# A change to a kernel

A Trainium2 kernel in Tile. Each change is traced through the code before it is run; then its result is given, and at the end why.

## The inputs

From the reference program:

~~~python
D_MODEL = 2048
BATCH = 1
SEQ = 512
DEPTH = 1
N_BRANCH = 4
BRANCH_W = 1024
POOL_W = BRANCH_W
POOL_WINDOWS = (2, 4, 8, 16)
POOL_GROUPS = len(POOL_WINDOWS)
POOL_GW = POOL_W // POOL_GROUPS
SGU_W = BRANCH_W
SGU_HEADS = 8
SGU_HD = SGU_W // SGU_HEADS
CHUNK = 128
N_Q_HEADS = 16
N_KV_HEADS = 2
Q_PER_KV = N_Q_HEADS // N_KV_HEADS
HEAD_DIM = 64
ATTN_W = N_Q_HEADS * HEAD_DIM
KV_W = N_KV_HEADS * HEAD_DIM
WINDOW = 128
BLOCK = 128
NUM_BUCKETS = 32
MAX_DISTANCE = 128
CONV_W = BRANCH_W
CONV_K = 31
ALPHA = (2 * DEPTH) ** 0.25
BETA = (8 * DEPTH) ** -0.25
LN_EPS = 1e-5
IN_SPLITS = (POOL_W, POOL_W,
             SGU_W, SGU_W, SGU_W,
             ATTN_W, KV_W, KV_W, ATTN_W,
             2 * CONV_W, CONV_W,
             N_BRANCH * D_MODEL)
D_IN = sum(IN_SPLITS)
SPLIT_POINTS = [int(p) for p in np.cumsum(IN_SPLITS)[:-1]]
kernel_name = "hybrid_pool_sgu_swa_conv_gated_deepnorm"
_drawn_inputs = setup_inputs
def setup_inputs(seed: int = 0) -> dict:
    key = jax.random.key(seed)
    ks = jax.random.split(key, 20)
    nrm = lambda k, shape: jax.random.normal(k, shape, dtype=jnp.float32)
    return {
        "x": nrm(ks[0], (BATCH, SEQ, D_MODEL)),
        "w_in": nrm(ks[1], (DEPTH, D_MODEL, D_IN)) * D_MODEL ** -0.5,
        "pool_w": nrm(ks[2], (DEPTH, POOL_GROUPS, POOL_GW, POOL_GW)) * POOL_GW ** -0.5,
        "pool_scale": 1.0 + 0.1 * nrm(ks[3], (DEPTH, POOL_W)),
        "sgu_ln_g": 1.0 + 0.1 * nrm(ks[4], (DEPTH, SGU_W)),
        "sgu_ln_b": 0.1 * nrm(ks[5], (DEPTH, SGU_W)),
        "sgu_w": nrm(ks[6], (DEPTH, SGU_HEADS, CHUNK, CHUNK)) * 0.5 * CHUNK ** -0.5,
        "sgu_b": 1.0 + 0.1 * nrm(ks[7], (DEPTH, SGU_HEADS, CHUNK)),
        "attn_sinks": 0.5 * nrm(ks[8], (DEPTH, N_Q_HEADS)),
        "rel_bias": 0.5 * nrm(ks[9], (NUM_BUCKETS, N_Q_HEADS)),
        "conv_w": nrm(ks[10], (DEPTH, CONV_K, CONV_W)) * CONV_K ** -0.5,
        "conv_b": 0.02 * nrm(ks[11], (DEPTH, CONV_W)),
        "conv_ln_g": 1.0 + 0.1 * nrm(ks[12], (DEPTH, CONV_W)),
        "conv_ln_b": 0.1 * nrm(ks[13], (DEPTH, CONV_W)),
        "w_branch": nrm(ks[14], (DEPTH, N_BRANCH, BRANCH_W, D_MODEL)) * BRANCH_W ** -0.5 * BETA,
        "w_out": nrm(ks[15], (DEPTH, D_MODEL, D_MODEL)) * D_MODEL ** -0.5 * BETA,
        "ln_g": 1.0 + 0.1 * nrm(ks[16], (DEPTH, D_MODEL)),
        "ln_b": 0.1 * nrm(ks[17], (DEPTH, D_MODEL)),
    }
def setup_inputs(seed=0):
    import zlib
    import numpy as np
    out = dict(_drawn_inputs(seed))
    spreads = {}
    factors = {'pool_scale': 7.227,
     'sgu_ln_g': 24.379,
     'sgu_ln_b': 23.122,
     'sgu_b': 6.051,
     'attn_sinks': 64.0,
     'rel_bias': 8.0,
     'conv_b': 8.0,
     'conv_ln_g': 8.0,
     'conv_ln_b': 8.0}
    for name, (base, spread) in spreads.items():
        noise = np.random.default_rng([zlib.crc32(name.encode()), seed]).standard_normal(out[name].shape)
        drawn = base * np.exp(spread * noise) if base else spread * noise
        out[name] = __import__('jax').numpy.asarray(drawn.astype(out[name].dtype))
    for name, factor in factors.items():
        out[name] = (out[name] * factor).astype(out[name].dtype)
    return out
~~~

## The kernel

This version passes the check below. Parts that the changes do not touch are left out, as marked.

~~~python
from collections import deque
from contextlib import ExitStack
import numpy as np
import concourse.bass as bass
import concourse.tile as tile
from concourse import mybir
from concourse.masks import make_identity
from concourse._compat import with_exitstack
F32 = mybir.dt.float32
F32R = mybir.dt.float32r
AF = mybir.ActivationFunctionType
ALU = mybir.AluOpType
AX = mybir.AxisListType
P = 128
S = 512
D = 2048
KT = D // P
W = 1024
WT = W // P
NB = S // P
NQ = 16
HD = 64
CK = 31
PAD = CK - 1
WINDOWS = (2, 4, 8, 16)
ALPHA = 2.0 ** 0.25
EPS = 1e-5
MASKED = -1e30
CH = 1024
AHEAD = 2
ORDER = (1, 0, 3, 2)
SIDE = 1728
QW = 1024
HELD = ("val", "gate", "bg", "ag", "dg")
PIECES = (
    [("val", None), ("gate", None), ("v", None)]
    + [("g", i) for i in range(8)]
    + [("bg", None), ("ag", None), ("dg", None)]
)
QUADS = len(PIECES)
HT = KT // 2
TILES = (
    [(n, j) for n in ("a", "u") for j in range(WT)]
    + [("k", 0), ("vv", 0)]
    + [(n, j) for j in range(WT) for n in ("q", "cg")]
)
SLOT = {t: n for n, t in enumerate(TILES)}
@with_exitstack
def kernel_body(
    ctx: ExitStack,
    tc: tile.TileContext,
    xt: bass.AP,
    x: bass.AP,
    wq: bass.AP,
    wt: bass.AP,
    wb: bass.AP,
    wo: bass.AP,
    poolw: bass.AP,
    pcol: bass.AP,
    sgu_g: bass.AP,
    sgu_bt: bass.AP,
    sgu_bias: bass.AP,
    sguw: bass.AP,
    relb: bass.AP,
    sinks: bass.AP,
    onehot: bass.AP,
    invc: bass.AP,
    ln_g: bass.AP,
    ln_b: bass.AP,
    out: bass.AP,
):
    nc = tc.nc
    V, A, G, T = nc.vector, nc.scalar, nc.gpsimd, nc.tensor
    misc = ctx.enter_context(tc.tile_pool(name="misc", bufs=1))
    small = ctx.enter_context(tc.tile_pool(name="small", bufs=2))
    const = ctx.enter_context(tc.tile_pool(name="const", bufs=1))
    stream = ctx.enter_context(tc.tile_pool(name="stream", bufs=3))
    dram = ctx.enter_context(tc.tile_pool(name="dram", bufs=1, space=bass.MemoryType.DRAM))
    xH = const.tile([P, 4, HT, 2 * P], F32R, name="xH")
    xL = const.tile([P, 4, HT, 2 * P], F32R, name="xL")
    col = misc.tile([P, WT * CK + 4 * WT], F32, name="col")
    ones = misc.tile([P, P], F32, name="ones")
    ident = misc.tile([P, P], F32, name="ident")
    epst = misc.tile([P, 1], F32, name="epst")
    sink = misc.tile([P, NQ], F32, name="sink")
    edge = misc.tile([P, len(WINDOWS) * 16], F32, name="edge")
    flat = [t.rearrange("p a k s -> p (a k s)").rearrange("p (d s) -> p d s", s=S) for t in (xH, xL)]
    def cw(j, k):
        return col[:, j * CK + k:j * CK + k + 1]
    def vec(i, j):
        o = WT * CK + i * WT + j
        return col[:, o:o + 1]
    pools = {}
    def bank():
        if "pairs" in pools:
            return pair()[:, 0]
        return pools["psum"].tile([P, S], F32, name="ps", tag="ps")
    def half(name, bufs=None):
        bufs = bufs or (4 if name == "t" else 2)
        return pools["tmp"].tile([P, S], F32, name=name, tag=name, bufs=bufs)
    def split(src, hi, lo):
        A.copy(out=hi, in_=src)
        V.tensor_tensor(out=lo, in0=src, in1=hi.bitcast(F32), op=ALU.subtract)
    def chunk(tag):
        pool = stream if tag == "ra" else pools["quad"]
        return pool.tile([P, CH], F32, name=tag, tag=tag, bufs=4)
    def load_raw(ap):
        n = ap.shape[-1]
        raw = chunk("ra")
        nc.sync.dma_start(out=raw[:, :n], in_=ap)
        return raw[:, :n]
    def split_new(raw):
        n = raw.shape[-1]
        hi = stream.tile([P, CH], F32R, name="hi", tag="hi")
        lo = stream.tile([P, CH], F32R, name="lo", tag="lo")
        split(raw, hi[:, :n], lo[:, :n])
        return hi, lo
    def load_split(ap):
        return split_new(load_raw(ap))
    def mm3(ps, aH, aL, bH, bL, start, stop):
        T.matmul(ps, lhsT=aH, rhs=bH, start=start, stop=False)
        T.matmul(ps, lhsT=aH, rhs=bL, start=False, stop=False)
        T.matmul(ps, lhsT=aL, rhs=bH, start=False, stop=stop)
    bg = deque()
    pace = [0]
    def drain(n=None):
        n = len(bg) if n is None else n
        while n > 0 and bg:
            f = bg.popleft()
            n -= 1
            if f is None:
                break
            f()
    def flush():
        while bg:
            drain()
    plan = []
    def do(f, *a):
        plan.append((None, lambda: f(*a)))
    def task(prep, f):
        plan.append((prep, f))
    def mm(ap, f):
        task(lambda: load_split(ap), f)
    def run():
        todo = [prep for prep, _ in plan if prep is not None]
        ready = deque()
        nxt = 0
        for prep, f in plan:
            if prep is None:
                f()
                continue
            while nxt < len(todo) and sum(max(len(r) // 2, 1) for r in ready) <= AHEAD:
                ready.append(todo[nxt]())
                nxt += 1
            drain(pace[0])
            f(*ready.popleft())
    def xmov(t, kt):
        return t[:, kt // HT:4:2, kt % HT]
    box = {}
    def open_box(name, j):
        if "pairs" in pools:
            p = pair()
            box[name, j], box[name, j + 1] = p[:, 0], p[:, 1]
        else:
            box[name, j] = bank()
    def half_tile(name, j, c, hi, lo, ks=range(8)):
        if (name, j) not in box:
            open_box(name, j)
        for k in ks:
            kt = c * 8 + k
            s_ = slice(k * P, (k + 1) * P)
            mm3(box[name, j].rearrange("p (a b) -> p a b", a=2), hi[:, s_], lo[:, s_],
                xmov(xH, kt), xmov(xL, kt), kt == 0, kt == KT - 1)
    def proj(name, j, mid=()):
        for c in range(2):
            mm(wt[SLOT[name, j], c], lambda hi, lo, c=c: half_tile(name, j, c, hi, lo))
            if c == 0:
                for h in mid:
                    do(h)
    kept = {}
    def bring_kept(name, j, place=None):
        if place is None:
            place = pools["tmp"].tile([P, CH], F32, name="tr", tag="tr", bufs=4)
        r = kept[name, j] = place.rearrange("p (t c) -> p t c", t=NB)
        nc.sync.dma_start(out=r, in_=hD[HELD.index(name), :, :, j * P:(j + 2) * P].rearrange("t p c -> p t c"))
    def turn_kept(name, j):
        r = kept.pop((name, j))
        for i in range(2):
            if "psum" in pools or i == 0:
                open_box(name, j + i)
            for t in range(NB):
                T.transpose(out=box[name, j + i][:, t * P:(t + 1) * P], in_=r[:, t, i * P:(i + 1) * P],
                            identity=ident)
    def put_y(i, j, src):
        nc.gpsimd.dma_start(out=yD[i, j], in_=src)
    opened = []
    def enter(name, space=None):
        p = tc.tile_pool(name=name, bufs=1) if space is None else tc.tile_pool(name=name, bufs=8, space=space)
        opened.append(p)
        return p.__enter__()
    def leave(at=-1):
        opened.pop(at).__exit__(None, None, None)
    G.memset(ones, 1.0)
    G.memset(epst, EPS)
    warm = small.tile([P, 3], F32, name="mv", tag="mv")
    A.copy(out=warm[:, 0:1], in_=epst)
    make_identity(nc, ident)
    etop = dram.tile([NQ, 384], F32, name="etop")
    etab = dram.tile([NQ, P, 384], F32, name="etab")
    vD = dram.tile([NB, P, W], F32, name="vD")
    gD = dram.tile([len(ORDER), NB, P, D], F32, name="gD")
    hD = dram.tile([len(HELD), NB, P, W], F32, name="hD")
    mD = dram.tile([len(WINDOWS), P, 2, S], F32, name="mD")
    yD = dram.tile([len(ORDER), WT, P, S], F32, name="yD")
    q = {}
    xs = {}
    side = deque()
    SUMS = ("S2", "s3", "s4")
    def enter_q():
        p = pools["quad"] = enter("quad")
        q["H"] = p.tile([P, len(SUMS), HT, 2 * P], F32R, name="sH")
        q["L"] = p.tile([P, len(SUMS), HT, 2 * P], F32R, name="sL")
        q["n"] = 0
        for n, a in enumerate(("x11", "x12", "s1", "x22")):
            q[a] = (xH[:, n], xL[:, n])
        for n, a in enumerate(SUMS):
            q[a] = (q["H"][:, n], q["L"][:, n])
    def pair():
        n = q["n"] % 4
        q["n"] += 1
        return pools["pairs"].tile([P, 2, S], F32, name=f"pr{n}", tag=f"pr{n}", bufs=1)
    def wide(name):
        return pools["quad"].tile([P, 2, S], F32, name=name, tag="o", bufs=4)
    def load_x(n, h):
        t = xs[n, h] = chunk("rc") if n < 2 else wide("o").rearrange("p a b -> p (a b)")
        return t
    def xcalc(dst, a, b_, op, h):
        V.tensor_tensor(out=xs[dst, h], in0=xs[a, h], in1=xs[b_, h], op=op)
    def xsplit(n, ops, h, part=slice(0, CH)):
        hi, lo = (t[:, 4 * h:4 * h + 4].rearrange("p k s -> p (k s)")[:, part] for t in ops)
        split(xs[n, h][:, part], hi, lo)
    def plain(n, h, part=slice(0, CH)):
        xsplit(n, (xH[:, n], xL[:, n]), h, part)
    PLACE = {"11": "ra", "22": "rc", "21": "rc"}
    TAKES = {"p1": "11", "p5": "11", "m6": "11", "p3": "22", "m7": "22", "p2": "21", "p4": "11"}
    ADDS = {"p1": "12", "p5": "22", "m6": "21", "p3": "12"}
    raw = {}
    def block(n, role, c):
        return wq[n, ("11", "12", "21", "22").index(role), c]
    def fetch(n, role, c):
        if n < QUADS:
            t = raw[n, role, c] = chunk(PLACE[role])
            nc.sync.dma_start(out=t, in_=block(n, role, c))
    def prep_of(n, prod, c):
        def prep():
            if n == 0 and side:
                side.popleft()()
            if n == 0 and prod == "p1":
                fetch(0, "11", c)
            if n == 0 and prod == "p5":
                fetch(0, "22", c)
            if n == 0 and prod == "p5" and c == 0:
                for h in range(2):
                    xsplit(3, q["s1"], h)
            t = raw[n, TAKES[prod], c]
            made = split_new(t)
            if prod in ADDS:
                nc.gpsimd.dma_start(out=t, in_=block(n, ADDS[prod], c), accum_op=ALU.add)
            if prod == "m7":
                fetch(n, "21", c)
            if prod == "p2":
                fetch(n + 1, "22", c)
            if prod == "p4":
                fetch(n + 1, "11", c)
            if n == QUADS - 1 and prod == "p4":
                back(c)
            return made
        return prep
    def back(c):
        h = c % 2
        if c < 2:
            xs[2, h] = chunk("rc")
            nc.sync.dma_start(out=xs[2, h], in_=xt[2, h])
        else:
            plain(2, h)
    AOP = {"p1": "x11", "p5": "s1", "m6": "S2", "p2": "x12", "m7": "s3", "p3": "s4", "p4": "x22"}
    def use_of(n, prod, c):
        def f(hi, lo):
            if c == 0:
                q["ps"] = pair()
            ps = q["ps"]
            aH, aL = q[AOP[prod]]
            for k in range(2):
                kt = 2 * c + k
                ks = slice(k * S, (k + 1) * S)
                for t in range(2):
                    ts_ = slice(t * P, (t + 1) * P)
                    mm3(ps[:, t], aH[:, kt, ts_], aL[:, kt, ts_], hi[:, ks], lo[:, ks], kt == 0, kt == HT - 1)
        return f
    def spill(n, t, th, ch):
        ts_, cs = slice(2 * th, 2 * th + 2), slice(ch * S, (ch + 1) * S)
        name, i = PIECES[n]
        if name == "v":
            d = vD[ts_, :, cs]
        elif name == "g":
            A.activation(out=t, in_=t, func=AF.Sigmoid)
            i, hq = divmod(i, 2)
            d = gD[i, ts_, :, hq * QW + ch * S:hq * QW + (ch + 1) * S]
        else:
            d = hD[HELD.index(name), ts_, :, cs]
        nc.scalar.dma_start(out=d.rearrange("t p c -> p t c"), in_=t)
    def quad(n, between=None):
        def prod(name, f):
            for c in range(4):
                task(prep_of(n, name, c), use_of(n, name, c))
            do(lambda: f(q["ps"]))
        def tt(out, a, b_, op):
            V.tensor_tensor(out=out, in0=a, in1=b_, op=op)
        def p1(ps):
            q["P"] = wide("o")
            A.copy(out=q["P"], in_=ps)
        def p5(ps):
            q["p5"] = ps
        def m6(ps):
            v2 = q["V"] = wide("o")
            d = q["d"] = wide("o")
            tt(v2, ps, q["P"], ALU.add)
            tt(d, q["p5"], v2, ALU.subtract)
        def p3(ps):
            t = wide("o")
            tt(t, ps, q["d"], ALU.add)
            spill(n, t, 0, 1)
        def m7(ps):
            tt(q["V"], ps, q["V"], ALU.add)
            tt(q["d"], q["d"], ps, ALU.subtract)
            spill(n, q["d"], 1, 1)
        def p2(ps):
            tt(q["P"], ps, q["P"], ALU.add)
            spill(n, q["P"], 0, 0)
        def p4(ps):
            tt(q["V"], ps, q["V"], ALU.add)
            spill(n, q["V"], 1, 0)
        for name, f in (("p1", p1), ("p5", p5), ("m6", m6), ("p3", p3), ("m7", m7), ("p2", p2), ("p4", p4)):
            prod(name, f)
            for step in (between or {}).get(name, ()):
                do(*step)
    dd = {}
    def enter_d():
        p = enter("poolD")
        dd["x"] = p.tile([P, WT, PAD + S], F32, name="glu")
        dd["y"] = p.tile([P, WT, S], F32, name="conv")
        p.tile([P, 272], F32, name="pad")
        G.memset(dd["x"][:, :, 0:PAD], 0.0)
    def conv(j, k):
        src = dd["x"][:, j, k:k + S]
        y = dd["y"][:, j]
        if k == 0:
            V.tensor_scalar(out=y, in0=src, scalar1=cw(j, 0), scalar2=vec(0, j),
                            op0=ALU.mult, op1=ALU.add)
        else:
            V.scalar_tensor_tensor(out=y, in0=src, scalar=cw(j, k), in1=y,
                                   op0=ALU.mult, op1=ALU.add)
    def hold_a(j):
        A.copy(out=dd["x"][:, j, PAD:], in_=box["a", j])
    def pool_mix():
        room = dd["y"].rearrange("p a b -> p (a b)")
        wins = [room[:, i * 1056:(i + 1) * 1056].rearrange("p (a b) -> p a b", a=2) for i in range(2)]
        add = lambda o, x0, x1, op: bg.append(lambda: V.tensor_tensor(out=o, in0=x0, in1=x1, op=op))
        for g in range(len(WINDOWS)):
            xx = dd["x"][:, 2 * g:2 * g + 2, PAD - 16:]
            cur = xx
# ... lines 372 to 378 left out
            bg.append(lambda g=g, cur=cur, xx=xx: V.scalar_tensor_tensor(
                out=xx[:, :, 32:], in0=cur[:, :, 32:], scalar=1.0 / WINDOWS[g], in1=xx[:, :, 32:],
                op0=ALU.mult, op1=ALU.subtract))
            add(xx[:, :, 16:32], w0, xx[:, :, 16:32], ALU.subtract)
        bg.append(None)
        for g in range(len(WINDOWS)):
            bg.append(lambda g=g: nc.sync.dma_start(out=mD[g], in_=dd["x"][:, 2 * g:2 * g + 2, PAD:]))
    def bring_glu(j):
        bring_kept("val", j, dd["y"][:, j:j + 2].rearrange("p a b -> p (a b)"))
        bring_kept("gate", j, dd["x"][:, j:j + 2].rearrange("p a b -> p (a b)")[:, :CH])
    def turn_glu(j):
        turn_kept("val", j)
        turn_kept("gate", j)
        V.memset(dd["x"][:, j:j + 2, 0:PAD], 0.0)
        fin_glu(j)
        fin_glu(j + 1)
    def fin_glu(j):
        t = dd["x"][:, j, PAD:]
        A.activation(out=t, in_=box["gate", j], func=AF.Sigmoid)
        V.tensor_tensor(out=t, in0=box["val", j], in1=t, op=ALU.mult)
        if j % 2:
            for k in range(CK):
                for jj in (j - 1, j):
                    bg.append(lambda jj=jj, k=k: conv(jj, k))
    def conv_norm():
        y = dd["y"]
        scr = [dd["x"][:, i, 0:S] for i in range(4)]
        tot, mu, sq, rs = scr
        add = lambda o, a, c: V.tensor_tensor(out=o, in0=a, in1=c, op=ALU.add)
        bg.append(lambda: add(tot, y[:, 0], y[:, 1]))
        for j in range(2, WT):
            bg.append(lambda j=j: add(tot, tot, y[:, j]))
        bg.extend([None, None])
        def mean():
            ps = bank()
            T.matmul(ps, lhsT=ones, rhs=tot, start=True, stop=True)
            A.mul(out=mu, in_=ps, mul=1.0 / W)
        bg.append(mean)
        bg.append(None)
        for j in range(WT):
            bg.append(lambda j=j: V.tensor_tensor(out=y[:, j], in0=y[:, j], in1=mu, op=ALU.subtract))
        def square(j):
            if j == 0:
                A.activation(out=sq, in_=y[:, 0], func=AF.Square)
            else:
                t = dd["x"][:, 4 + j % 4, 0:S]
                A.activation(out=t, in_=y[:, j], func=AF.Square)
                add(sq, sq, t)
        for j in range(WT):
            bg.append(lambda j=j: square(j))
        bg.extend([None, None])
        def var():
            ps = bank()
            T.matmul(ps, lhsT=ones, rhs=sq, start=True, stop=True)
            A.activation(out=rs, in_=ps, func=AF.Sqrt, scale=1.0 / W, bias=epst)
        bg.append(var)
        bg.append(None)
        bg.append(lambda: V.reciprocal(out=rs, in_=rs))
        for j in range(WT):
            bg.append(lambda j=j: V.tensor_tensor(out=y[:, j], in0=y[:, j], in1=rs, op=ALU.mult))
        bg.append(None)
        bg.append(lambda: [A.activation(out=y[:, j], in_=y[:, j], func=AF.Silu,
                                        scale=vec(1, j), bias=vec(2, j)) for j in range(WT)])
    def fin_d(j):
        s = half("s")
        A.activation(out=s, in_=box["dg", j], func=AF.Silu)
        t = half("t")
        V.tensor_tensor(out=t, in0=dd["y"][:, j], in1=s, op=ALU.mult)
        put_y(3, j, t)
    def set_pace(n):
        pace[0] = n
    def first_two():
        def prep():
            x = {(n, h): load_x(n, h) for h in range(2) for n in (0, 2)}
            w = [chunk("ra") for _ in range(2)]
            hl = [[stream.tile([P, CH], F32R, name=n, tag=n) for n in ("hi", "lo")] for _ in range(2)]
            near, far = slice(0, S), slice(S, CH)
            def both_x(h, part):
                for n, eng in ((0, nc.sync), (2, nc.scalar)):
                    eng.dma_start(out=x[n, h][:, part], in_=xt[n, h][:, part])
            def weights(i, part):
                nc.sync.dma_start(out=w[i][:, part], in_=wt[i, 0][:, part])
            both_x(0, near)
            weights(0, near)
            both_x(0, far)
            weights(0, far)
            weights(1, slice(0, CH))
            both_x(1, near)
            both_x(1, far)
            def split_w(i, part):
                split(w[i][:, part], *(t[:, part] for t in hl[i]))
            def split_x(h, part):
                for n in (0, 2):
                    plain(n, h, part)
            split_x(0, near)
            split_w(0, near)
            split_x(0, far)
            split_w(0, far)
            split_w(1, slice(0, CH))
            split_x(1, near)
            split_x(1, far)
            return (*hl[0], *hl[1])
        def f(h0, l0, h1, l1):
            for ks in (range(4), range(4, 8)):
                half_tile("a", 0, 0, h0, l0, ks)
                half_tile("a", 1, 0, h1, l1, ks)
        task(prep, f)
    def bring(n, h):
        nc.sync.dma_start(out=load_x(n, h), in_=xt[n, h])
    def both(f, *a):
        for h in range(2):
            f(*a, h)
    side.extend(
        [lambda n=n, h=h: bring(n, h) for n in (1, 3) for h in range(2)]
        + [lambda n=n, h=h: plain(n, h) for n in (1, 3) for h in range(2)]
        + [lambda: both(xcalc, 3, 2, 3, ALU.subtract), lambda: both(xcalc, 2, 0, 2, ALU.subtract),
           lambda: both(xcalc, 0, 3, 0, ALU.subtract), lambda: both(xcalc, 1, 1, 0, ALU.add)]
        + [lambda n=n, a=a, h=h: xsplit(n, q[a], h) for n, a in ((0, "S2"), (2, "s3"), (1, "s4")) for h in range(2)]
    )
    def project_a():
        first_two()
        for c in range(2):
            for j in range(WT):
                if (c, j) in ((0, 0), (0, 1)):
                    continue
                def prep(j=j, c=c):
                    made = load_split(wt[SLOT["a", j], c])
                    side.popleft()()
                    return made
                task(prep, lambda hi, lo, j=j, c=c: half_tile("a", j, c, hi, lo))
                if c == 1:
                    do(hold_a, j)
    def spin():
        open_box("a", 0)
        for _ in range(31):
            T.matmul(box["a", 0][:, :P], lhsT=ones, rhs=ones, start=True, stop=True)
    def from_pairs():
        flush()
        leave()
        del pools["pairs"]
        leave()
        pools["psum"] = enter("psum", bass.MemoryType.PSUM)
        pools["tmp"] = enter("tmp")
    enter_d()
    enter_q()
    pools["pairs"] = enter("pairs", bass.MemoryType.PSUM)
    spin()
    nc.gpsimd.dma_start(out=col, in_=pcol)
    nc.gpsimd.dma_start(out=sink, in_=sinks.partition_broadcast(P))
    nc.gpsimd.dma_start(out=edge, in_=invc)
    set_pace(1)
    project_a()
    do(pool_mix)
    for n in range(QUADS):
        if n == 2:
            do(flush)
            names = ("p5", "m6", "p3", "m7", "p2")
            steps = {p: [] for p in names}
            for i, j in enumerate(range(0, WT, 2)):
                steps[names[i + 1]].append((turn_glu, j))
                steps[names[i]].append((bring_glu, j))
            quad(n, steps)
            do(conv_norm)
        else:
            quad(n)
    do(from_pairs)
    a = {"m": {}}
    def load_mix(g):
        p = pools["tmp"] if g == 0 else a["p"]
        a["m", g] = [p.tile([P, 2, S], F32R, name=f"{n}{g}") for n in ("mH", "mL")]
        m = chunk("ra")
        nc.sync.dma_start(out=m.rearrange("p (a b) -> p a b", a=2), in_=mD[g])
        split(m, *(t.rearrange("p a b -> p (a b)") for t in a["m", g]))
    def enter_a():
        a["p"] = enter("poolA")
        for g in range(1, len(WINDOWS)):
            load_mix(g)
        bring_kept("dg", 2)
    b = {}
    def enter_b():
        p = enter("poolB")
        b["vn"] = p.tile([P, NB, W], F32, name="vn")
        b["ws"] = p.tile([P, WT, P], F32, name="ws")
        b["bs"] = p.tile([P, WT, P], F32, name="bs")
        b["g"] = p.tile([P, W], F32, name="g_bc")
        b["b"] = p.tile([P, W], F32, name="b_bc")
        lhs = p.tile([33, NQ], F32, name="bl")
        rhs = p.tile([33, 384], F32, name="br")
        esb = p.tile([NQ, 384], F32, name="esb")
        for t in range(NB):
            nc.gpsimd.dma_start(out=b["vn"][:, t], in_=vD[t])
        nc.gpsimd.dma_start(out=b["g"], in_=sgu_g.partition_broadcast(P))
        nc.gpsimd.dma_start(out=b["b"], in_=sgu_bt.partition_broadcast(P))
        nc.gpsimd.dma_start(out=b["ws"], in_=sguw)
        nc.gpsimd.dma_start(out=b["bs"], in_=sgu_bias.partition_broadcast(P))
        nc.gpsimd.dma_start(out=lhs[0:32], in_=relb)
        nc.gpsimd.dma_start(out=rhs, in_=onehot)
        G.memset(lhs[32:33], 1.0)
        for h in range(WT):
            G.affine_select(out=b["ws"][:, h], in_=b["ws"][:, h], pattern=[[1, P]],
                            compare_op=ALU.is_ge, fill=0.0, base=0, channel_multiplier=-1)
        b["lhs"], b["rhs"], b["esb"] = lhs, rhs, esb
    def v_norm(t):
        vt = b["vn"][:, t]
        st = small.tile([P, 2, 6], F32, name="st", tag="st")
        for h in range(2):
            V.bn_stats(out=st[:, h], in_=vt[:, h * S:(h + 1) * S])
        mv = small.tile([P, 3], F32, name="mv", tag="mv")
        V.bn_aggr(out=mv[:, 0:2], in_=st)
        rs = mv[:, 2:3]
        A.activation(out=rs, in_=mv[:, 1:2], func=AF.Sqrt, bias=epst)
        V.reciprocal(out=rs, in_=rs)
        V.tensor_scalar(out=vt, in0=vt, scalar1=mv[:, 0:1], scalar2=rs,
                        op0=ALU.subtract, op1=ALU.mult)
        V.tensor_tensor(out=vt, in0=vt, in1=b["g"], op=ALU.mult)
        V.tensor_tensor(out=vt, in0=vt, in1=b["b"], op=ALU.add)
    def sgu(h):
        ps = bank()
        for t in range(NB):
            T.matmul(ps[:, t * P:(t + 1) * P], lhsT=b["vn"][:, t, h * P:(h + 1) * P],
                     rhs=b["ws"][:, h], start=True, stop=True)
        b["sp", h] = ps
    def fin_b(h):
        s = half("s")
        A.activation(out=s, in_=box["bg", h], func=AF.Silu)
        t = half("t")
        V.tensor_tensor(out=t.rearrange("p (a b) -> p a b", b=P),
                        in0=b["sp", h].rearrange("p (a b) -> p a b", b=P),
                        in1=b["bs"][:, h].unsqueeze(1).broadcast_to([P, NB, P]), op=ALU.add)
        V.tensor_tensor(out=t, in0=box["u", h], in1=t, op=ALU.mult)
        V.tensor_tensor(out=t, in0=t, in1=s, op=ALU.mult)
        put_y(1, h, t)
    def bias_rows():
        ps = bank()
        T.matmul(ps[:NQ, :384], lhsT=b["lhs"], rhs=b["rhs"], start=True, stop=True)
        V.tensor_copy(out=b["esb"], in_=ps[:NQ, :384])
        nc.sync.dma_start(out=etop, in_=b["esb"])
    def bias_table(i):
        hs = slice(4 * i, 4 * i + 4)
        nc.sync.dma_start(out=etab[hs].rearrange("h r c -> r h c"),
                          in_=etop[hs].unsqueeze(0).broadcast_to([P, 4, 384]))
    coming = [(load_mix, 0), (bring_kept, "ag", 0), (bring_kept, "dg", 0), (bring_kept, "ag", 2)]
    def branch_b():
        do(enter_b)
        for j in (0, 2, 4, 6):
            do(bring_kept, "bg", j)
        proj("u", 0)
        do(v_norm, 0)
        proj("u", 1, [lambda: v_norm(1)])
        do(v_norm, 2)
        proj("u", 2, [lambda: v_norm(3)])
        for h in range(WT):
            if h % 2 == 0:
                do(turn_kept, "bg", h)
                do(*coming[h // 2])
            do(sgu, h)
            do(fin_b, h)
            if h == 0:
                do(bias_rows)
            elif h < 5:
                do(bias_table, h - 1)
            if h + 3 < WT:
                proj("u", h + 3)
        do(leave)
    branch_b()
    acc = {}
    def enter_z():
        p = enter("poolZ")
        acc["p"] = p
        y0 = [p.tile([P, WT, S], F32R, name=n) for n in ("yH", "yL")]
        acc["y"] = (y0, [t[:, 0:WT] for t in flat], [t[:, WT:] for t in flat], y0)
    def load_y(n, g):
        yH, yL = acc["y"][n]
        r = chunk("ra").rearrange("p (a b) -> p a b", b=S)
        nc.sync.dma_start(out=r, in_=yD[ORDER[n], 2 * g:2 * g + 2].rearrange("j p s -> p j s"))
        split(r, yH[:, 2 * g:2 * g + 2], yL[:, 2 * g:2 * g + 2])
    def load_s(n, cg):
        t = acc["p"].tile([P, NB, S], F32, name="gs", tag="gs", bufs=2)
        acc["s", n, cg] = t
        nc.gpsimd.dma_start(out=t, in_=gD[ORDER[n], :, :, cg * S:(cg + 1) * S].rearrange("t p c -> p t c"))
    def z_chunk(n, cg, c):
        def f(hi, lo):
            yH, yL = acc["y"][n]
            for k in range(2):
                kt = 2 * c + k
                ks = slice(k * S, (k + 1) * S)
                for t in range(NB):
                    if kt == 0:
                        acc["z", cg, t] = bank()
                    ts_ = slice(t * P, (t + 1) * P)
                    mm3(acc["z", cg, t], yH[:, kt, ts_], yL[:, kt, ts_], hi[:, ks], lo[:, ks],
                        kt == 0, kt == WT - 1)
        mm(wb[n, cg, c], f)
    def fin_z(n, cg):
        cs = slice(cg * S, (cg + 1) * S)
        for t in range(NB):
            m = acc["m"][:, t, cs]
            g = acc["s", n, cg][:, t]
            if n == 0:
                V.tensor_tensor(out=m, in0=acc["z", cg, t], in1=g, op=ALU.mult)
            else:
                V.tensor_tensor(out=g, in0=acc["z", cg, t], in1=g, op=ALU.mult)
                V.tensor_tensor(out=m, in0=m, in1=g, op=ALU.add)
    def turn_m(cg):
        for d in range(4 * cg, 4 * cg + 4):
            ps = bank()
            for t in range(NB):
                T.transpose(out=ps[:, t * P:(t + 1) * P], in_=acc["m"][:, t, d * P:(d + 1) * P], identity=ident)
            split(ps, flat[0][:, d], flat[1][:, d])
            ds = slice(d % HT * 2 * P, (d % HT + 1) * 2 * P)
            r1, r3, r2, r4 = (r[:, ds] for r in acc["r"])
            first, second = ps[:, :2 * P], ps[:, 2 * P:]
            if d < HT:
                A.copy(out=r1, in_=second)
                V.tensor_tensor(out=r3, in0=first, in1=r1, op=ALU.subtract)
            else:
                V.tensor_tensor(out=r1, in0=r1, in1=second, op=ALU.subtract)
                V.scalar_tensor_tensor(out=r2, in0=r3, scalar=-1.0, in1=second, op0=ALU.mult, op1=ALU.subtract)
                V.tensor_tensor(out=r4, in0=first, in1=r2, op=ALU.add)
    def out_phase(n, hooks=None):
        for cg in range(4):
            for c in range(4):
                z_chunk(n, cg, c)
                for h in (hooks or {}).get((cg, c), ()):
                    do(h)
                if c == 0:
                    if cg < 3:
                        do(load_s, n, cg + 1)
                    elif n < 3:
                        do(load_s, n + 1, 0)
                if n < 3 and c == 1:
                    do(load_y, n + 1, cg)
                if n == 3 and cg and c == 1:
                    do(turn_m, cg - 1)
            do(fin_z, n, cg)
    def group_mm(g):
        def f(hi, lo):
            mH, mL = a["m", g]
            for dt in range(2):
                ps = bank()
                a["ps", 2 * g + dt] = ps
                for ct in range(2):
                    s_ = slice(ct * 256 + dt * P, ct * 256 + (dt + 1) * P)
                    mm3(ps, hi[:, s_], lo[:, s_], mH[:, ct], mL[:, ct], ct == 0, ct == 1)
        mm(poolw[g], f)
    def fin_ag(j):
        s = half("s")
        A.activation(out=s, in_=box["ag", j], func=AF.Silu)
        t = half("t")
        V.scalar_tensor_tensor(out=t, in0=a["ps", j], scalar=vec(3, j), in1=s,
                               op0=ALU.mult, op1=ALU.mult)
        put_y(0, j, t)
    do(enter_a)
    for g in range(len(WINDOWS)):
        group_mm(g)
        do(turn_kept, "ag", 2 * g)
        if g + 2 < len(WINDOWS):
            do(bring_kept, "ag", 2 * g + 4)
        for j in (2 * g, 2 * g + 1):
            do(fin_ag, j)
        do(turn_kept, "dg", 2 * g)
        if g + 2 < len(WINDOWS):
            do(bring_kept, "dg", 2 * g + 4)
        for j in (2 * g, 2 * g + 1):
            do(fin_d, j)
    def leave_d():
        leave()
        leave()
        leave(0)
        enter_z()
        pools["tmp"] = enter("tmp")
    do(leave_d)
    c = {}
    def enter_c():
        p = enter("poolC")
        c["p"] = p
        for h in range(2):
            c["q", h] = p.tile([P, S], F32R, name=f"q{h}")
            c["kH", h] = p.tile([P, S], F32R, name=f"kH{h}")
            c["kL", h] = p.tile([P, S], F32R, name=f"kL{h}")
            c["v", h] = p.tile([P, NB, P], F32R, name=f"v{h}")
    def load_bias(j):
        t = c["p"].tile([P, 2, 256], F32, name="bias", tag="bias", bufs=2)
        for h in range(2):
            nc.sync.dma_start(out=t[:, h], in_=bass.AP(
                tensor=etab.tensor, offset=etab[2 * j + h, 0, 127].offset, ap=[[383, P], [1, 256]]))
        c["bias", j] = t
    def fin_k():
        ps = box["k", 0]
        for h in range(2):
            src = ps[h * HD:(h + 1) * HD]
            for r in (slice(0, HD), slice(HD, P)):
                A.copy(out=c["kH", h][r], in_=src)
            for r in (slice(0, HD), slice(HD, P)):
                V.tensor_tensor(out=c["kL", h][r], in0=src, in1=c["kH", h][r].bitcast(F32), op=ALU.subtract)
    def fin_v():
        c["vv"] = half("t")
        A.copy(out=c["vv"], in_=box["vv", 0])
    def turn_v():
        ps = bank()
        for n in range(NB):
            ns = slice(n * P, (n + 1) * P)
            T.transpose(out=ps[:, ns], in_=c["vv"][:, ns], identity=ident)
        src = ps.rearrange("p (a b) -> p a b", b=P)
        for h in range(2):
            hs = slice(h * HD, (h + 1) * HD)
            split(src[:, :, hs], c["v", h][:, :, 0:HD], c["v", h][:, :, HD:P])
    def fin_q(j):
        for h in range(2):
            src = box["q", j][h * HD:(h + 1) * HD]
            hi = c["q", h][h * HD:(h + 1) * HD]
            lo = c["q", h][(1 - h) * HD:(2 - h) * HD]
            A.mul(out=hi, in_=src, mul=HD ** -0.5)
            V.scalar_tensor_tensor(out=lo, in0=src, scalar=HD ** -0.5, in1=hi.bitcast(F32),
                                   op0=ALU.mult, op1=ALU.subtract)
    def scores(j):
        kv = j // 4
        for h in range(2):
            t = c["p"].tile([P, NB, 256], F32, name="prob", tag="prob", bufs=2)
            c["t", j, h] = t
            for n0 in (0, 2):
                ps = bank()
                for n in (n0, n0 + 1):
                    k0 = P if n == 0 else 0
                    o = ps[:, (n % 2) * 256 + k0:(n % 2) * 256 + 256]
                    ks = slice((n - 1) * P + k0, (n + 1) * P)
                    qs = c["q", h][:, n * P:(n + 1) * P]
                    T.matmul(o, lhsT=qs, rhs=c["kH", kv][:, ks], start=True, stop=False)
                    T.matmul(o, lhsT=qs, rhs=c["kL", kv][:, ks], start=False, stop=True)
                bias = c["bias", j][:, h]
                if n0 == 0:
                    V.tensor_tensor(out=t[:, 0, P:], in0=ps[:, P:256], in1=bias[:, P:], op=ALU.add)
                    V.tensor_tensor(out=t[:, 1], in0=ps[:, 256:], in1=bias, op=ALU.add)
                else:
                    V.tensor_tensor(out=t[:, 2:4], in0=ps.rearrange("p (a b) -> p a b", b=256),
                                    in1=bias.unsqueeze(1).broadcast_to([P, 2, 256]), op=ALU.add)
    def softmax(j):
        for h in range(2):
            t = c["t", j, h]
            hq = 2 * j + h
            st = small.tile([P, 4, NB], F32, name="sm", tag="sm", bufs=4)
            m, l, e, r = (st[:, i] for i in range(4))
            def top(t=t, m=m, hq=hq):
                V.tensor_reduce(out=m[:, 0:1], in_=t[:, 0, P:], axis=AX.X, op=ALU.max)
                V.tensor_reduce(out=m[:, 1:4], in_=t[:, 1:4], axis=AX.X, op=ALU.max)
                V.tensor_scalar(out=m, in0=m, scalar1=sink[:, hq:hq + 1], scalar2=-1.0,
                                op0=ALU.max, op1=ALU.mult)
            def expo(t=t, m=m, l=l, e=e, hq=hq):
                A.activation(out=e, in_=m, func=AF.Exp, bias=sink[:, hq:hq + 1])
                for n in range(NB):
                    k0 = P if n == 0 else 0
                    A.activation(out=t[:, n, k0:], in_=t[:, n, k0:], func=AF.Exp,
                                 bias=m[:, n:n + 1], accum_out=l[:, n:n + 1])
            def norm(t=t, l=l, e=e, r=r):
                V.tensor_tensor(out=e, in0=e, in1=l, op=ALU.add)
                V.reciprocal(out=r, in_=e)
                for n in range(NB):
                    k0 = P if n == 0 else 0
                    V.tensor_scalar(out=t[:, n, k0:], in0=t[:, n, k0:], scalar1=r[:, n:n + 1],
                                    scalar2=None, op0=ALU.mult)
            bg.extend([top, expo, norm])
    def turn_p(j, n0):
        flush()
        for n in (n0, n0 + 1):
            k0 = 256 if n == 0 else 0
            ps = bank()
            for kb in range(2):
                if n == 0 and kb == 0:
                    continue
                for h in range(2):
# ... lines 849 to 851 left out
            pH = c["p"].tile([P, S], F32R, name="pH", tag="pH", bufs=2)
            pL = c["p"].tile([P, S], F32R, name="pL", tag="pL", bufs=2)
# ... lines 854 to 876 left out
    def fin_cg(j):
        s = half("sg", 3)
        A.activation(out=s, in_=box["cg", j], func=AF.Silu)
        c["s", j] = s
    def fin_c(j):
        mix_values(j, 2)
        t = half("t")
        V.tensor_tensor(out=t, in0=c["o", j], in1=c["s", j], op=ALU.mult)
        put_y(2, j, t)
    def mid_c(j):
        mix_values(j, 0)
        turn_p(j, 2)
# ... lines 889 to 915 left out
    def end_c():
        fin_c(last)
        leave()
        leave()
        p = acc["rp"] = enter("raws")
        acc["r"] = [p.tile([P, 2 * CH], F32, name=f"raw{i}", tag=f"raw{i}") for i in range(4)]
        acc["m"] = enter("merged").tile([P, NB, D], F32, name="merged")
# ... lines 923 to 934 left out
    def enter_o():
        p = enter("poolO")
        o["rows"] = p.tile([P, NB, D], F32, name="rows")
        for t in range(NB):
            nc.gpsimd.dma_start(out=o["rows"][:, t], in_=x[t * P:(t + 1) * P])
        for t in range(NB):
            o["st", t] = p.tile([P, 4, 6], F32, name=f"ost{t}")
            o["mv", t] = p.tile([P, 4], F32, name=f"omv{t}")
        u = [acc["p"].tile([P, NB, S], F32, name="gs", tag="gs", bufs=2) for _ in range(2)]
        o["d"], o["P"], o["V"] = u[0][:, 0:2], u[1][:, 0:2], u[1][:, 2:4]
    def load_ln(n, src):
        o[n] = acc["p"].tile([P, NB, S], F32, name="gs", tag="gs", bufs=2).rearrange("p a b -> p (a b)")
        nc.sync.dma_start(out=o[n], in_=src.partition_broadcast(P))
    def keep_w(g):
        r = o["raw", "keep", g]
        if g > 4:
            o["w", g] = split_new(r)
            return
        if g < 4:
            hi, lo = (y[:, 2 * g:2 * g + 2].rearrange("p a b -> p (a b)") for y in acc["y"][0])
        else:
            t = acc["rp"].tile([P, 2 * CH], F32R, name="raw1", tag="raw1")
            hi, lo = t[:, :CH], t[:, CH:]
        split(r, hi, lo)
        o["w", g] = (hi, lo)
    def fin_o(e, t):
        r = o["rows"][:, t, e * S:(e + 1) * S]
        V.scalar_tensor_tensor(out=r, in0=r, scalar=ALPHA, in1=o["ps", e, t], op0=ALU.mult, op1=ALU.add)
        V.bn_stats(out=o["st", t][:, e], in_=r)
# ... lines 964 to 970 left out
        def part(c0, c1):
            cs = slice(c0, c1)
            return o["rows"][:, t, cs], o["g"][:, cs], o["b"][:, cs]
        def store(eng, c0, c1):
            eng.dma_start(out=out[t * P:(t + 1) * P, c0:c1], in_=o["rows"][:, t, c0:c1])
# ... lines 976 to 986 left out
    def first_turn():
        turn_m(3)
        leave()
        enter_o()
    def plain_group(e):
        for g in range(8):
            def f(hi, lo, g=g):
                for k in range(2):
                    kt = 2 * g + k
                    ws = slice(k * S, (k + 1) * S)
                    for t in range(NB):
                        if kt == 0:
                            o["ps", e, t] = bank()
                        ts_ = slice(t * P, (t + 1) * P)
                        mm3(o["ps", e, t], flat[0][:, kt, ts_], flat[1][:, kt, ts_], hi[:, ws], lo[:, ws],
                            kt == 0, kt == KT - 1)
# ... lines 1003 to 1009 left out
    def out_sum(n, i):
        for h in range(2):
            hs = slice(h * CH, (h + 1) * CH)
            split(acc["r"][i][:, hs], *(y.rearrange("p a b -> p (a b)")[:, n * 2 * CH:][:, hs]
                                        for y in acc["y"][0]))
    def out_operand(prod):
        if prod in ("p5", "p3", "m6", "m7"):
            n = int(prod in ("m6", "m7"))
            return [y.rearrange("p a b -> p (a b)").rearrange("p (n k s) -> p n k s", n=2, k=HT)[:, n]
                    for y in acc["y"][0]]
        ks, ts_ = {"p1": (0, 0), "p2": (1, 0), "p4": (1, 1)}[prod]
        return [t[:, ks * HT:(ks + 1) * HT, ts_ * 2 * P:(ts_ + 1) * 2 * P] for t in flat]
    turns = [0]
    def out_raw(place):
        if place == "ra":
            return chunk("ra")
        n = turns[0] % 4
        turns[0] += 1
        return acc["r"][(0, 2)[n // 2]][:, n % 2 * CH:(n % 2 + 1) * CH]
    def out_fetch(role, c):
        k, e = int(role[0]) - 1, int(role[1]) - 1
        t = o["raw", role, c] = out_raw(PLACE[role])
        nc.sync.dma_start(out=t, in_=wo[e, 4 * k + c])
    def out_keep(g):
        t = o["raw", "keep", g] = out_raw("rc" if g < 4 else "ra")
        nc.sync.dma_start(out=t, in_=wo[3, g])
# ... lines 1036 to 1054 left out
    def out_use(prod, c):
        def f(hi, lo):
            if c == 0:
                o["q"] = [bank(), bank()]
            aH, aL = out_operand(prod)
            for k in range(2):
                kt = 2 * c + k
                ks = slice(k * S, (k + 1) * S)
                for t in range(2):
                    ts_ = slice(t * P, (t + 1) * P)
                    mm3(o["q"][t], aH[:, kt, ts_], aL[:, kt, ts_], hi[:, ks], lo[:, ks], kt == 0, kt == HT - 1)
        return f
    def out_quad():
        def part(th, ch):
            return o["rows"][:, 2 * th:2 * th + 2, ch * S:(ch + 1) * S]
        def with_ps(out, other, op, ps, flip=False):
            for t in range(2):
                x0, x1 = (other[:, t], ps[t]) if flip else (ps[t], other[:, t])
                V.tensor_tensor(out=out[:, t], in0=x0, in1=x1, op=op)
        def residual(r, t):
            V.scalar_tensor_tensor(out=r, in0=r, scalar=ALPHA, in1=t, op0=ALU.mult, op1=ALU.add)
        def stats(th, ch):
            for t in (2 * th, 2 * th + 1):
                V.bn_stats(out=o["st", t][:, ch], in_=o["rows"][:, t, ch * S:(ch + 1) * S])
        def p1(ps):
            for t in range(2):
                A.copy(out=o["P"][:, t], in_=ps[t])
            residual(part(0, 0), o["P"])
        def p5(ps):
            o["p5"] = ps
            out_sum(0, 3)
        def m6(ps):
            with_ps(o["V"], o["P"], ALU.add, ps)
            with_ps(o["d"], o["V"], ALU.subtract, o["p5"])
            residual(part(0, 1), o["d"])
            out_sum(1, 1)
        def p3(ps):
            with_ps(part(0, 1), part(0, 1), ALU.add, ps)
            stats(0, 1)
        def m7(ps):
            with_ps(o["d"], o["d"], ALU.subtract, ps, True)
            with_ps(o["V"], o["V"], ALU.add, ps)
            residual(part(1, 1), o["d"])
            residual(part(1, 0), o["V"])
            stats(1, 1)
            load_ln("g", ln_g)
            load_ln("b", ln_b)
        def p2(ps):
            with_ps(part(0, 0), part(0, 0), ALU.add, ps)
            stats(0, 0)
        def p4(ps):
            with_ps(part(1, 0), part(1, 0), ALU.add, ps)
            stats(1, 0)
# ... lines 1108 to 1115 left out
    def last_o(t):
        o["ps", 3, t] = bank()
        ts_ = slice(t * P, (t + 1) * P)
        for kt in range(KT):
            hi, lo = o["w", kt // 2]
            ws = slice(kt % 2 * S, (kt % 2 + 1) * S)
            mm3(o["ps", 3, t], flat[0][:, kt, ts_], flat[1][:, kt, ts_], hi[:, ws], lo[:, ws], kt == 0, kt == KT - 1)
        fin_o(3, t)
        norm_o(t)
    for t in range(NB):
        do(last_o, t)
    for _ in range(4):
        do(leave)
    run()
def _buckets():
    import math
    n = np.arange(128, dtype=np.int32)
    nf = np.maximum(n, 1).astype(np.float32)
    large = 16 + (np.log(nf / np.float32(16)) / np.float32(math.log(8.0)) * np.float32(16)).astype(np.int32)
    return np.where(n < 16, n, np.minimum(large, 31))
def _shape_constants():
    onehot = np.zeros((33, 384), np.float32)
    for i in range(384):
        d = 255 - i
        if 0 <= d < 128:
            onehot[_BUCKET[d], i] = 1.0
        else:
            onehot[32, i] = MASKED
    inv = np.zeros((len(WINDOWS), 16), np.float32)
    for g, w in enumerate(WINDOWS):
        inv[g] = np.float32(1.0) / np.minimum(np.arange(16) + 1, w).astype(np.float32)
    return onehot, np.ascontiguousarray(np.broadcast_to(inv.reshape(1, -1), (P, inv.size)))
_BUCKET = _buckets()
def _lay_out(i):
    x = np.asarray(i["x"])[0]
    w_in = np.asarray(i["w_in"])[0]
    base = {"a": 0, "ag": 1024, "u": 2048, "bg": 4096, "q": 5120, "k": 6144, "vv": 6272, "cg": 6400,
            "val": 7424, "gate": 8448, "dg": 9472,
            "g0": 10496, "g1": 12544, "g2": 14592, "g3": 16640}
    wt = np.empty((len(TILES), 2, P, CH), np.float32)
    for n, (name, j) in enumerate(TILES):
        cols = w_in[:, base[name] + j * P:base[name] + (j + 1) * P]
        wt[n] = cols.reshape(2, 8, P, P).transpose(0, 2, 1, 3).reshape(2, P, CH)
    w_b = np.asarray(i["w_branch"])[0]
    wb = np.empty((len(ORDER), 4, 4, P, CH), np.float32)
    for n, br in enumerate(ORDER):
        wb[n] = w_b[br].reshape(4, 2, P, 4, S).transpose(3, 0, 2, 1, 4).reshape(4, 4, P, CH)
# ... lines 1163 to 1194 left out
def kernel(**inputs):
# ... lines 1196 to 1199 left out
    for name, a in _lay_out(inputs).items():
        a = np.ascontiguousarray(a)
        arrays[f"in_{name}"] = a
        args.append(nc.dram_tensor(f"in_{name}", a.shape, mybir.dt.from_np(a.dtype), kind="ExternalInput").ap())
    args.append(nc.dram_tensor("out_0", (S, D), F32, kind="ExternalOutput").ap())
# ... lines 1205 to 1209 left out
~~~

## The check

Each version is built for the chip and then run in the instruction-level simulator with its race detector on. The run must end, and the outputs must be finite and agree with the reference within bounds. A version can fail by a data race, a semaphore race, a deadlock, NaN or inf, wrong values, a read of memory that it has not written, or a refusal by the build. The simulator fills memory that was never written with NaN and refuses most reads of bytes that still belong to an earlier tile. Tile gives a tile its slot at its first write; tiles of one tag take their slots in the order in which the code first writes them, while other ready work may be reordered; a deadlock over slots is found when the kernel is built.

## Change 1, to the kernel above

~~~diff
--- before.py
+++ after.py
@@ -91,10 +91,14 @@
         o = WT * CK + i * WT + j
         return col[:, o:o + 1]
     pools = {}
+    halves = deque()
     def bank():
-        if "pairs" in pools:
+        if "wide" in pools:
             return pair()[:, 0]
-        return pools["psum"].tile([P, S], F32, name="ps", tag="ps")
+        if not halves:
+            p = pair()
+            halves.extend((p[:, 0], p[:, 1]))
+        return halves.popleft()
     def half(name, bufs=None):
         bufs = bufs or (4 if name == "t" else 2)
         return pools["tmp"].tile([P, S], F32, name=name, tag=name, bufs=bufs)
@@ -158,7 +162,7 @@
         return t[:, kt // HT:4:2, kt % HT]
     box = {}
     def open_box(name, j):
-        if "pairs" in pools:
+        if "wide" in pools:
             p = pair()
             box[name, j], box[name, j + 1] = p[:, 0], p[:, 1]
         else:
@@ -186,7 +190,7 @@
     def turn_kept(name, j):
         r = kept.pop((name, j))
         for i in range(2):
-            if "psum" in pools or i == 0:
+            if "wide" not in pools or i == 0:
                 open_box(name, j + i)
             for t in range(NB):
                 T.transpose(out=box[name, j + i][:, t * P:(t + 1) * P], in_=r[:, t, i * P:(i + 1) * P],
@@ -514,14 +518,12 @@
             T.matmul(box["a", 0][:, :P], lhsT=ones, rhs=ones, start=True, stop=True)
     def from_pairs():
         flush()
-        leave()
-        del pools["pairs"]
-        leave()
-        pools["psum"] = enter("psum", bass.MemoryType.PSUM)
+        del pools["wide"]
+        leave(1)
         pools["tmp"] = enter("tmp")
     enter_d()
     enter_q()
-    pools["pairs"] = enter("pairs", bass.MemoryType.PSUM)
+    pools["pairs"] = pools["wide"] = enter("pairs", bass.MemoryType.PSUM)
     spin()
     nc.gpsimd.dma_start(out=col, in_=pcol)
     nc.gpsimd.dma_start(out=sink, in_=sinks.partition_broadcast(P))
~~~

### Trace

1. Hunks in order.
 - Hunk 1: `bank()` tests `"wide" in pools`. Otherwise it takes halves from the new deque `halves`, two per `pair()`. This touches tags `pr0`..`pr3`, each `[P, 2, S]` F32 with `bufs=1`, in place of tag `ps`, eight one-bank slots.
 - Hunk 2: `open_box` tests `"wide"`, where it tested `"pairs"`.
 - Hunk 3: `turn_kept` tests `"wide" not in pools`, where it tested `"psum" in pools`.
 - Hunk 4: `from_pairs` deletes the key `wide`, closes `opened[1]`, keeps the PSUM pool `pairs`, and enters `tmp`. No `psum` pool is made. At entry, `pools["pairs"]` and `pools["wide"]` name the same pool.

2. The phase before `from_pairs`: does anything differ there? `"wide"` is set in the same statement as `"pairs"`, ahead of `spin()`. `bank()`, `open_box` and `turn_kept` therefore take the same branches as before, and `halves` stays empty, because the wide branch returns `pair()[:, 0]` first. The `bank()` calls of `conv_norm` (`mean`, `var`) go through `bg`, and `from_pairs` runs `flush()` ahead of `del pools["wide"]`, so they still see the wide branch. This phase is unchanged.

3. The pool stack: does `leave(1)` close the right pool? `opened` is poolD, quad, pairs. Index 1 is quad. Afterwards it is poolD, pairs, and with `tmp` it is poolD, pairs, tmp. The old list was poolD, psum, tmp, of the same length. Later, `leave_d` pops poolA, then tmp, then index 0, which is poolD. The count at `for _ in range(4): do(leave)` is the same too. Quad is closed under a pool that sits in PSUM, not in SBUF, so its SBUF neighbours are as before. This suspicion closes on the list above.

4. Banks and operand shapes. A pair is 2 × 512 × 4 = 4096 bytes per partition, so a half is 2048 bytes, one bank exactly. Four tags make 16 KiB, all of PSUM, and no second PSUM pool is opened any more. The Trainium skill's PSUM page says that a first matmul clears written-bits over the whole 2 KiB bank of its output. With one half per bank, `start=True` in one half does not clear the other's bits. `ps[:NQ, :384]`, `ps.rearrange(...)` and `ps[:, t * P:(t + 1) * P]` on `p[:, 0]` are slices of a `[P, 512]` view, legal for TensorE to write and for VectorE and ScalarE to read. No fault here.

5. Lifetimes. The slot unit is now a pair: its slot comes free only once every access to both halves is done. The old unit was one bank. Does some fifth pair get its first write before the last read of the first pair? The first trips after `from_pairs` have to be counted. Between `from_pairs` and the first projection run `enter_b` and four `bring_kept("bg", j)`, which open no bank. `halves` is empty, so the first `bank()` begins a new pair. Let its tag be prA, whatever `q["n"] % 4` is; the next are prB, prC, prD, and then prA again.

6. The calls in plan order, with the bank index:
 - `proj("u", 0)`: `half_tile` opens `box["u", 0]`, index 0, prA half 0.
 - `v_norm(0)`: none.
 - `proj("u", 1, ...)`: `box["u", 1]`, index 1, prA half 1.
 - `proj("u", 2, ...)`: index 2, prB half 0.
 - h = 0, `turn_kept("bg", 0)`: `"wide" not in pools` holds, so `open_box` is called for both i; bg0 is index 3 (prB half 1) and bg1 is index 4 (prC half 0).
 - `load_mix(0)`: none.
 - `sgu(0)`: index 5, prC half 1.
 - `fin_b(0)`: reads bg0, sp0 and u0, opens none.
 - `bias_rows`: index 6, prD half 0.
 - `proj("u", 3)`: index 7, prD half 1.
 - h = 1: `h % 2 == 0` fails, so there is no `turn_kept`; `sgu(1)` calls `bank()` with `halves` empty, hence a new `pair()` on tag prA, index 8.

7. What does the first write of index 8 need? Tag prA has `bufs=1`, so it needs the earlier prA tile released. That tile holds u0 and u1. u0 was last read in `fin_b(0)`: `V.tensor_tensor(out=t, in0=box["u", h], in1=t, op=ALU.mult)` with h = 0. u1 is read by the same line with h = 1, in `fin_b(1)`, which the plan places after `sgu(1)`: `do(sgu, h)`, then `do(fin_b, h)`.

8. Could the read of u1 be moved ahead of `sgu(1)`? Its other operand `t` is made one statement earlier from `in0=b["sp", h].rearrange("p (a b) -> p a b", b=P)` with h = 1. `b["sp", 1]` is index 8, the very tile that waits for a slot. So the matmuls of `sgu(1)` wait for the release of (u0, u1). The release waits for the VectorE multiply on u1, that multiply waits for `t`, and `t` waits for the matmuls of `sgu(1)`. Reordering cannot break a chain of true data dependences.

9. Does the old count explain why the kernel passed? With single banks, index 8 needed only index 0, that is u0, whose last read in `fin_b(0)` precedes `sgu(1)`. u1 kept its own slot, and index 9 was the first to need it: `proj("u", 4)`, after `fin_b(1)`. The pairing alone forms the cycle. Both counts agree with the eight slots of the passing code.

10. Can the starting tag or parity rescue it? The starting tag only rotates the names, since four pairs always lie between two uses of one tag. Parity would need an odd bank taken after `from_pairs` and before u0. The only plan entries in that gap are `enter_b` (DMAs, memset, selects) and `bring_kept` (DMA). `drain(pace[0])` finds `bg` empty after `flush()`. Nothing shifts the pairing.

11. Remaining places, briefly. In `z_chunk`, four banks per `cg` are two whole pairs if parity is even. In `fin_ag`, `a["ps", j]` and the `turn_kept` banks have mixed lifetimes as well. Parts of `turn_p` and `mix_values` are left out and are not judged. All of these come later in the plan than `sgu(1)`.

12. Weighing. Bank legality, the pool stack and the wide phase close. The cycle of steps 7 and 8 involves one slot, one tile holding it and a data chain back to the waiter; it does not depend on timing, and it is met at the second head of branch B. Since such a slot cycle is found when the kernel is built, the forecast is a deadlock reported at build time over the pair slot that holds u0 and u1, ahead of any numeric comparison.

Verdict before the run: it deadlocks (chance of passing: 3 in 100).

### Result

The version deadlocked.

~~~text
DeadlockException: Deadlock detected!
Tile pr0_8691 (needed by I-8692, InstMatmult from kernel.py::600) is waiting for a slot of tag 'pr0' (without tag= or offset=, a tile's tag is its name) of pool 'pairs' (bufs=1); all of that tag's slots are held by pr0_8385.
Tile pr1_8764 (needed by I-8765, InstMatmult from kernel.py::196) is waiting for a slot of tag 'pr1' (without tag= or offset=, a tile's tag is its name) of pool 'pairs' (bufs=1); all of that tag's slots are held by pr1_8536.
Tile pr3_8848 (needed by I-8849, InstMatmult from kernel.py::600) is waiting for a slot of tag 'pr3' (without tag= or offset=, a tile's tag is its name) of pool 'pairs' (bufs=1); all of that tag's slots are held by pr3_8627.
Tile tr_8930 (needed by I-8931, InstDMACopy from kernel.py::189) is waiting for a slot of tag 'tr' (without tag= or offset=, a tile's tag is its name) of pool 'tmp' (bufs=4); all of that tag's slots are held by tr_8373, tr_8375, tr_8377, tr_8773.
Tile hi_8736 (needed by I-8738, InstTensorCopy from kernel.py::106) is waiting for a slot of tag 'hi' (without tag= or offset=, a tile's tag is its name) of pool 'stream' (bufs=3); all of that tag's slots are held by hi_8633, hi_8663, hi_8706.
Tile pr2_9005 (needed by I-9006, InstMatmult from kernel.py::600) is waiting for a slot of tag 'pr2' (without tag= or offset=, a tile's tag is its name) of pool 'pairs' (bufs=1); all of that tag's slots are held by pr2_8775.
Tile ra_8891 (needed by I-8892, InstDMACopy from kernel.py::114) is waiting for a slot of tag 'ra' (without tag= or offset=, a tile's tag is its name) of pool 'stream' (bufs=4); all of that tag's slots are held by ra_8734, ra_8788, ra_8818, ra_8861.
If the tiles on a line above must be live at the same time, raise bufs= for their tag or give some of them another tag.
  line 1207, in kernel: with tile.TileContext(nc) as tc:
~~~

## Trying a fix

Steps 7 and 8 found it: pr0_8691 is the pair for sp1, needed by I-8692 at line 600, and pr0_8385 is the held pair of u0 and u1. The repair must pair banks by lifetime and let a new pair take any free slot.

~~~diff
--- before.py
+++ after.py
@@ -163,5 +163,5 @@
     box = {}
     def open_box(name, j):
-        if "wide" in pools:
+        if name not in ("k", "vv", "q", "cg"):
             p = pair()
             box[name, j], box[name, j + 1] = p[:, 0], p[:, 1]
@@ -191,5 +191,5 @@
         r = kept.pop((name, j))
         for i in range(2):
-            if "wide" not in pools or i == 0:
+            if i == 0:
                 open_box(name, j + i)
             for t in range(NB):
@@ -233,5 +233,5 @@
         n = q["n"] % 4
         q["n"] += 1
-        return pools["pairs"].tile([P, 2, S], F32, name=f"pr{n}", tag=f"pr{n}", bufs=1)
+        return pools["pairs"].tile([P, 2, S], F32, name=f"pr{n}", tag="pr", bufs=4)
     def wide(name):
         return pools["quad"].tile([P, 2, S], F32, name=name, tag="o", bufs=4)
@@ -667,4 +667,6 @@
                 for t in range(NB):
                     if kt == 0:
+                        if t == 0:
+                            halves.clear()
                         acc["z", cg, t] = bank()
                     ts_ = slice(t * P, (t + 1) * P)
~~~

At sp1 the live pairs are u0/u1, u2/u3 and bg0/bg1; sp0/rows is free, so a fourth slot serves. Later heads of branch B also need at most four. The z banks fill two aligned pairs, leaving two for attention. PSUM stays at 16 KiB. The risk is the left-out attention code, which may likely hold more than two further pairs and deadlock again; the printed lifetimes speak against it. Chance of passing: 77 in 100.

The patched version passed the check.

The run confirms that the patched version builds and gives right values in the simulator; it was not run on a chip. The patch cures the fault and keeps one PSUM pool cut into halves. It gives up banks opened singly for `u` and the kept tiles, so `u3` holds room before its projection. The forecast on attention guessed at left-out lines. No run tested `halves.clear()` or any other hunk alone, so none is proven needed.

## Why change 1 failed

A slot is held until every access to its tile is done, so where the waiting pair can take no other slot, neither half of the pair that holds it may have a last read that depends on the waiting pair. Here each tag `pr0` to `pr3` had `bufs=1`, so sp1 could take only the slot of u0 and u1. The rule comes from the code and the message. Before the change, each bank was its own tile among eight slots of tag `ps`, so u1's unfinished life held back no other bank's slot.

Two more pairs in the message close the same way. pr3_8848 holds sp3, and pr3_8627 holds the `bias_rows` bank and u3, which `fin_b(3)` reads after sp3. Counting on with single banks, pr2_9005 begins with sp5, and pr2_8775 holds sp2 and u5, which `fin_b(5)` reads with the product of sp5. The pr1, `tr`, `hi` and `ra` lines are likely queues behind these.

On a chip. The build stops while the instructions are being ordered, so no program exists and nothing reaches a chip.

The trace in hindsight. The forecast was right. Step 8 decided it: the release of (u0, u1) waits for a product that needs sp1, which sits in the waiting pair.

Step 10 is false where it says "four pairs always lie between two uses of one tag"; three lie between. Step 9 is false where it says that index 8 "needed only index 0" and that "index 9 was the first to need it": the eight slots shared the tag `ps`, and a new bank could take any free one, such as that of bg0 or sp0. Step 9 is false too where it says "The pairing alone forms the cycle": the single slot of each tag is needed as well. The pair of bg1 and sp0 can be read out without sp1, and the message shows its slot of `pr2` already given to pr2_8775, but sp1 could not take a slot of another tag. That neither the starting tag nor parity rescues the version still stands.

Step 12 is true of the cycle it names; the trace did not look for further cycles of the same form, such as those between u3 and sp3 and between u5 and sp5. Step 11 left `turn_p` and `mix_values` unjudged, and nothing in the forecast rested on them. The patched version passed with those lines as they were.

To carry over. When a change puts two separately used banks into one tile, number the banks in code order. At each new tile whose tag has no free slot, check that at least one tile holding a slot of that tag can finish the reads of both halves without the waiting tile. With `bufs=1` there is only one such tile.
